# A change to a kernel

A Trainium2 kernel in raw Bass. Each change is traced through the code before it is run; then its result is given, and at the end why.

## The inputs

From the reference program:

~~~python
D_MODEL = 1024
BATCH = 1
SEQ = 512
DEPTH = 2
PLE_DIM = 256
A_HEADS = 8
A_HEAD_DIM = 64
IDX_HEADS = 4
IDX_DIM = 64
TOPK_MAX = 256
B_HEADS = 8
B_NOPE = 64
B_ROPE = 32
B_V = 64
Q_LORA = 384
KV_LORA = 256
C_CH = 512
CONV_W = 31
N_BRANCH = 3
BRANCH_W = 512
FF = (8 * D_MODEL + 3 * 256 - 1) // (3 * 256) * 256
ROPE_THETA = 10000.0
Q_BLOCK = 128
LN_EPS = 1e-5
RMS_EPS = 1e-6
ALPHA = (2 * DEPTH) ** 0.25
OUT_SCALE = (8 * DEPTH) ** -0.25
IN_SIZES = (A_HEADS * A_HEAD_DIM, A_HEAD_DIM, A_HEAD_DIM,
            IDX_HEADS * IDX_DIM, IDX_DIM, IDX_HEADS,
            Q_LORA, KV_LORA, B_ROPE,
            2 * C_CH,
            N_BRANCH * D_MODEL)
IN_SPLITS = tuple(int(v) for v in np.cumsum(IN_SIZES)[:-1])
N_IN = int(sum(IN_SIZES))
kernel_name = "hybrid_dsa_mla_conformer_deepnorm"
_drawn_inputs = setup_inputs
def setup_inputs(seed: int = 0) -> dict:
    key = jax.random.key(seed)
    ks = jax.random.split(key, 24)
    f32 = jnp.float32
    nrm = lambda k, shp, sc: jax.random.normal(k, shp, f32) * sc
    L, D = DEPTH, D_MODEL
    offset = jax.random.randint(ks[2], (BATCH, 1), 0, SEQ, dtype=jnp.int32)
    return {
        "x": nrm(ks[0], (BATCH, SEQ, D), 1.0),
        "p": nrm(ks[1], (DEPTH, BATCH, SEQ, PLE_DIM), 1.0),
        "positions": offset + jnp.arange(SEQ, dtype=jnp.int32)[None, :],
        "w_in": nrm(ks[3], (L, D, N_IN), D ** -0.5),
        "b_gate": nrm(ks[4], (L, N_BRANCH, D), 0.02),
        "q_norm_g": 1.0 + nrm(ks[5], (L, Q_LORA), 0.02),
        "w_uq": nrm(ks[6], (L, Q_LORA, B_HEADS * (B_NOPE + B_ROPE)), Q_LORA ** -0.5),
        "kv_norm_g": 1.0 + nrm(ks[7], (L, KV_LORA), 0.02),
        "w_ukv": nrm(ks[8], (L, KV_LORA, B_HEADS * (B_NOPE + B_V)), KV_LORA ** -0.5),
        "conv_w": nrm(ks[9], (L, CONV_W, C_CH), CONV_W ** -0.5),
        "conv_b": nrm(ks[10], (L, C_CH), 0.02),
        "conv_ln_g": 1.0 + nrm(ks[11], (L, C_CH), 0.02),
        "conv_ln_b": nrm(ks[12], (L, C_CH), 0.02),
        "w_branch": nrm(ks[13], (L, N_BRANCH, BRANCH_W, D), BRANCH_W ** -0.5 * OUT_SCALE),
        "w_out": nrm(ks[14], (L, D, D), D ** -0.5 * OUT_SCALE),
        "ln1_g": 1.0 + nrm(ks[15], (L, D), 0.02),
        "ln1_b": nrm(ks[16], (L, D), 0.02),
        "w_ffn_in": nrm(ks[17], (L, D, 2 * FF), D ** -0.5),
        "w_ffn_out": nrm(ks[18], (L, FF, D), FF ** -0.5 * OUT_SCALE),
        "w_ple_gate": nrm(ks[19], (L, D, D), D ** -0.5),
        "w_ple_proj": nrm(ks[20], (L, PLE_DIM, D), PLE_DIM ** -0.5 * OUT_SCALE),
        "ln2_g": 1.0 + nrm(ks[21], (L, D), 0.02),
        "ln2_b": nrm(ks[22], (L, D), 0.02),
    }
def setup_inputs(seed=0):
    import zlib
    import numpy as np
    out = dict(_drawn_inputs(seed))
    spreads = {}
    factors = {'b_gate': 8.0,
     'q_norm_g': 8.0,
     'w_uq': 3.286,
     'kv_norm_g': 8.0,
     'conv_b': 8.0,
     'conv_ln_g': 8.0,
     'conv_ln_b': 8.0}
    for name, (base, spread) in spreads.items():
        noise = np.random.default_rng([zlib.crc32(name.encode()), seed]).standard_normal(out[name].shape)
        drawn = base * np.exp(spread * noise) if base else spread * noise
        out[name] = __import__('jax').numpy.asarray(drawn.astype(out[name].dtype))
    for name, factor in factors.items():
        out[name] = (out[name] * factor).astype(out[name].dtype)
    return out
~~~

## The kernel

This version passes the check below. Parts that the changes do not touch are left out, as marked.

~~~python
from contextlib import ExitStack
import numpy as np
import concourse.bass as bass
from concourse import mybir
ALU = mybir.AluOpType
ACT = mybir.ActivationFunctionType
F32 = mybir.dt.float32
F32R = mybir.dt.float32r
I32 = mybir.dt.int32
P = 128
D = 1024
S = 512
L = 2
NT = S // P
DK = D // P
PLE = 256
AH, AD = 8, 64
IH, ID = 4, 64
TOPK = min(256, S // 4)
BH, BN, BR, BV = 8, 64, 32, 64
BQ = BN + BR
QL, KVL = 384, 256
CC, CW = 512, 31
CK = CC // P
FF = (8 * D + 3 * 256 - 1) // (3 * 256) * 256
FK = FF // P
THETA = 10000.0
LN_EPS, RMS_EPS = 1e-5, 1e-6
ALPHA = float((2 * L) ** 0.25)
assert TOPK == P
C_QA = 0
C_KA = C_QA + AH * AD
C_VA = C_KA + AD
C_QI = C_VA + AD
C_KI = C_QI + IH * ID
C_WI = C_KI + ID
C_CQ = C_WI + IH
C_CKV = C_CQ + QL
C_KR = C_CKV + KVL
C_CA = C_KR + BR
C_CG = C_CA + CC
C_GATE = C_CG + CC
N_IN = C_GATE + 3 * D
NEG = -1e30
TAKEN = -3e38
TOKEN_GROUPS = [("idx", 452, 2, 4), ("cq", 416, 2, 4), ("ckv", 256, 4, 2), ("qa", 512, 2, 4)]
TOKEN_GROUPS += [("uq", 384, 2, 2)] * 2 + [("ukv", 512, 2, 1)] * 2
GROUP_K = {"idx": DK, "cq": DK, "ckv": DK, "qa": DK, "uq": QL // P, "ukv": KVL // P}
OUTS = NT * len(TOKEN_GROUPS)
G_KI, G_KA, G_VA, G_WI = 256, 320, 384, 448
T_CONV = 14
T_U = T_CONV + 4
T_GATE = T_U + 6 + 4
GATES = 3 * DK
T_BR = T_GATE + GATES
T_OUT = T_BR + 12
T_PP = T_OUT + DK
T_R = T_PP + 4
NR, NG = 2, DK // 2
NS = NG + FK - NR
T_S = T_R + 2 * NR
T_FO = T_S + 2 * NS
PARTS = -(-FK // DK)
TILES = T_FO + PARTS * DK
assert TILES % 4 == 0
TILE = 1024
LEAD = 3
WS = 4
STAT = (0, 6)
FILL, FILL_BANK = ((3, 0, 0), (6, 3, 9)), (7, 4)
FIRST = 452
POOL_OUT = (7, 6)
OUT_ORDER = (0, 1, 7, 2, 6, 3, 4, 5)
EARLY = 2
SQUARES_AT = {4 * PARTS + 1: (0, 1), 4 * PARTS + 2: (2,), 5 * PARTS: (3, 4), 6 * PARTS: (5,), 7 * PARTS: (6,)}
IN_BANK = 5
TOTAL_BANK = (6, 5)
START = 1
# ... lines 79 to 83 left out
NPAR = _at
HALVED = PAR["gq"]
UNITS = 2 * AH * NT
GATE_ORDER = ([(0, n) for n in range(DK)] + [(2, n) for n in range(4)] + [(1, n) for n in range(DK)]
              + [(2, n) for n in range(4, DK)])
TURN_LAG, VALUE_LAG, NORM_LAG = 2, 3, 4
SLOTS = UNITS + VALUE_LAG
PREP = {4 * h - 3: ("B", h) for h in range(1, BH)}
PREP |= {UNITS // 2 + 8 * p - 3: ("A", p) for p in range(AH // 2)}
HEADS = UNITS // NT
PT = 3 * P
Y_SPLIT = {57 + c: c for c in range(4)}
KA_SLOT = 8
SELECT_ROUNDS, SELECT_FRONT = TOPK // 8, 12
SELECT = [(k, part, qt) for k in range(SELECT_ROUNDS) for part in range(2) for qt in range(NT - 1, 0, -1)]
SELECT_LATE = SELECT[6 * SELECT_FRONT:]
LATE_SLOT = 2
KEEP_SLOT = LATE_SLOT + len(SELECT_LATE) // 2
POOL_TAPS = 14
POOL_TAPS_AT = {T_GATE + LEAD + n: range(2 * n, 2 * n + 2) for n in range(POOL_TAPS // 2)}
V_LOW_AT = {T_GATE + LEAD + n: h for h, n in enumerate((2, 3, 5, 6, 7, 9, 10), 1)}
KA_LOW_AT = T_GATE + LEAD + POOL_TAPS // 2
CONV_ORDER = (1, 0, 2, 3)
TAPS = [(j, k) for j in CONV_ORDER for k in range(POOL_TAPS if j == 0 else 0, CW)]
# ... lines 108 to 113 left out
CONV_ADD_AT = {1: T_GATE + 17, 2: T_GATE + 21, 3: T_BR + 2}
SWISH_AT = {3: (0, 1, 2), 4: (3, 4)}
# ... lines 116 to 146 left out
STEPS = attention_steps()
TURN_AT, LOW_AT, BANK_AT = {}, {}, {}
for _kind, _n in STEPS:
    if _kind in ("rope", "prep", "prep keys", "turn", "value"):
        _part = "k" if _kind == "prep keys" else "q" if _kind == "prep" and _n[0] == "B" else ""
        _item = ("prep" if _kind == "prep keys" else _kind, _n, _part)
        BANK_AT[_item] = 2 + len(BANK_AT) % 3
        if _kind != "value":
            TURN_AT[_item] = len(TURN_AT)
        if _item[0] in ("rope", "prep"):
            LOW_AT[_item] = len(LOW_AT)
BANKED = list(BANK_AT)
TURNS, LOWS = len(TURN_AT), len(LOW_AT)
def last_reader(which):
    mixer, n = which
    if mixer == "B":
        return 4 * n - 5 if n >= 2 else None
    return UNITS // 2 + 8 * (n - 2) + 7 if n >= 2 else 4 * (BH - 2 + n) + 3
def ready_at(unit):
    half = UNITS // 2
    return ("prep", ("B", unit // NT), "k") if unit < half else ("prep", ("A", (unit - half) // (2 * NT)), "")
HALF = S // 2
HT = TILE // 2
RING = 2 * WS
KH = DK // 2
FFN_UNITS = []
for _j in range(NS):
    FFN_UNITS += [("a11", _j), ("s3", _j)] + ([("s4", _j - 1)] if _j else [])
    FFN_UNITS += [("s2", _j), ("a12", _j), ("a22", _j), ("s1", _j)]
FFN_UNITS.append(("s4", NS - 1))
UNIT_AT = {u: i for i, u in enumerate(FFN_UNITS)}
NU = len(FFN_UNITS)
LOW_UNITS = [u for u in FFN_UNITS if u[0] not in ("a11", "a12", "a22")]
LOW_UNIT_AT = {u: i for i, u in enumerate(LOW_UNITS)}
NLOW = len(LOW_UNITS)
PRODUCT = {"a11": ("x", 0, 0), "a12": ("x", KH, 0), "s4": ("x", KH, HALF), "s1": ("t", 0, 0), "s3": ("t", 1, 0),
           "s2": ("t", 2, 0), "a22": ("t", 3, 0)}
A_BANK, E_BANK, B_BANK, G_BANK, S1_BANK, S2_BANK, S4_BANK = (0, 1), 2, 3, 4, 5, 6, 7
R_BANKS = ((2, 3), (1, 4))
T3, T2, T4, T1 = 1, 2, 3, 0
T_MADE = {T3: 4, T2: 8, T4: 12, T1: 13}
T_ORDER = (T3, T2, T4, T1)
def ffn_steps():
    act = [(-9, ("t high", T3)), (-8.9, ("t high", T2)), (-8.8, ("gate", 0)), (-4.4, ("gate", 1)), (-1.4, ("t high", T4)),
           (1.2, ("t high", T1)), (10, ("hidden high", 0)), (17, ("hidden high", 1))]
    act += [(1.6 + 0.6 * j, ("bias", j)) for j in range(DK)]
    dve = [(-9, ("t", T3)), (-8.95, ("t", T2)), (-8.9, ("tile low", T_R + 3)), (-8.8, ("t low", T3)),
           (-8.7, ("t low", T2)), (-8.6, ("hidden", 0)), (-6, ("sum3", 0)), (-4.6, ("sum1", 0)), (-3.9, ("sum4", 0)),
           (-1.4, ("t", T4)), (-0.3, ("t", T1)), (-0.2, ("t low", T4)), (-0.1, ("t low", T1)), (1.55, ("hidden", 1)),
           (11, ("hidden low", 0)), (18, ("hidden low", 1))]
    pool = []
    for i, (kind, j) in enumerate(FFN_UNITS):
        act.append((i - (6 if kind in ("a12", "a22") else 5) + 0.5, ("high", i)))
        if kind not in ("a11", "a12", "a22"):
            dve.append((i - 4 + 0.5, ("low", i)))
    for j in range(NS):
        at = {kind: UNIT_AT[(kind, j)] for kind in PRODUCT}
        late = 1 if j < NG else 0
        act += [(at["a11"] + 1, ("m1", j)), (at["s3"] + 1, ("m7", j)), (at["s2"] + 1, ("u2", j)),
                (at["a12"] + 2 + late, ("th first", j)), (at["s4"] + 1, ("th second", j))]
        if j >= NG:
            act += [(at["a22"] + 3, ("high first", j)), (at["s4"] + 3, ("high second", j))]
        dve += [(at["a12"] + 1, ("c11", j)), (at["a22"] + 1, ("c21", j)), (at["s1"] + 1, ("c22", j)),
                (at["a22"] + 2 + late, ("product first", j)), (at["a22"] + 4, ("low first", j)),
                (at["s4"] + 2, ("product second", j)), (at["s4"] + (3 if late else 4), ("low second", j)),
                (at["s2"] - 6, ("sum2", j))]
        if j:
            dve.append((at["a11"] - 1 + 0.6, ("sum4", j)))
        pool += [(at[kind] - 5, ("low", at[kind])) for kind in ("a11", "a12", "a22")]
        if j < NS - 1:
            at = UNIT_AT[("a11", j + 1)]
            dve += [(at - 6 if j else 1.56, ("sum3", j + 1)), (at - 4.4, ("sum1", j + 1))]
    act += [(NU - 6 + 0.6, ("tile", 0)), (NU - 4 + 0.6, ("tile", 1)), (NU - 2 + 0.6, ("tile", 2))]
    return [sorted(steps, key=lambda step: step[0]) for steps in (act, dve, pool)]
FFN_ACT, FFN_DVE, FFN_POOL = ffn_steps()
def raw_count(t):
    if t < T_S + 4:
        return t // 2 + 1
    if t < T_FO:
        return T_S // 2 + (t - T_S) // 4 + 1
    return T_S // 2 + NS // 2 + (t - T_FO) // 2 + 1
RAWS = raw_count(TILES - 1)
SCRATCH_T = 9
SCRATCH = SCRATCH_T + IH * (NT - 1)
FRONT = [("tile", t) for t in range(T_CONV)] + [("scratch", n) for n in range(4)] + [("tile", T_CONV)]
FRONT += [("scratch", n) for n in range(4, SCRATCH_T)] + [("tile", T_CONV + 1)]
for _q, _after in enumerate(([("tile", T_CONV + 2)], [("first half", T_CONV + 3)], [("tile", T_CONV + 3)])):
    FRONT += [("scratch", SCRATCH_T + IH * _q + _h) for _h in range(IH)] + _after
FRONT += [("tile", t) for t in range(T_U, T_GATE)]
CONV_PLACE = {}
for _j in range(CK):
    for _v in range(2):
        CONV_PLACE[(T_CONV if _j < 2 else T_U + 2) + 2 * _j + _v] = (_j, _v)
V_FRONT, V_ATTN, V_CONV, V_LN1, V_LN2 = 128 - len(SELECT_LATE), 109 + len(SELECT_LATE), 5, 22, 22
VS_ATTN = V_FRONT
VS_CONV = VS_ATTN + V_ATTN
VS_LN1 = VS_CONV + V_CONV
VS_FI = VS_LN1 + V_LN1
V_FI = NR + NG + 3 * (NS - NG)
VS_LN2 = VS_FI + V_FI
V_LAYER = VS_LN2 + V_LN2
class Steps:
    def __init__(self, engine, semaphore):
        self.engine, self.semaphore, self.base, self.n = engine, semaphore, 0, 0
    def stage(self, base):
        self.base, self.n = base, 0
    def done(self, instruction):
        instruction.then_inc(self.semaphore, 1)
        self.n += 1
    def wait(self, back=0):
        self.engine.wait_ge(self.semaphore, self.base + (self.n - back))
    def end(self, name, n):
        assert self.n == n, f"{name} has {self.n} steps"
def build(nc, x_t, ple_t, pos, freq, weights, params, out):
    with ExitStack() as ctx:
        BASE = 2176
        def sb(name, offset, shape, dt=F32):
            return nc.alloc_sbuf_tensor_at("sb_" + name, shape, dt, offset=BASE + offset)
        def sem(name):
            return ctx.enter_context(nc.semaphore(name))
# ... lines 267 to 331 left out
        th = sb("th", 78336, [P, 2, S])
# ... lines 333 to 357 left out
        psum = ctx.enter_context(nc.psum_tensor("banks", [P, 8, 512], F32))
        raw_loaded = [sem("raw_loaded0"), sem("raw_loaded1")]
        hi_ready, lo_ready, tile_used = sem("hi_ready"), sem("lo_ready"), sem("tile_used")
# ... lines 361 to 406 left out
        unit_high, unit_low, unit_used = sem("unit_high"), sem("unit_low"), sem("unit_used")
        a11_low = sem("a11_low")
        sum1, sum3, sum2, sum4 = sem("sum1"), sem("sum3"), sem("sum2"), sem("sum4")
# ... lines 410 to 416 left out
        def width(qt):
            return (qt + 1) * P
        def wide(qt):
            return sum(width(q) for q in range(1, qt))
        def gate_at(g, j):
            return (ga, gb)[g][:, j] if g < 2 else gc[j // 4][:, j % 4]
        def conv(j):
            return hconv[:, j, CW - 1:CW - 1 + S]
        def column(name, j):
            return par[:, PAR[name] + j:PAR[name] + j + 1]
        def raw_tile(j, c):
            return wraw2[c][:] if j % 2 else wraw[:, c, :]
        def raw_unit(kind, j):
            if kind in ("a12", "a21"):
                return raw_tile(j, 0)[:, 0:HT] if kind == "a21" else raw_tile(j, 0)[:, HT:TILE]
            if kind in ("a11", "a22"):
                return raw_tile(j, 1)[:, 0:HT] if kind == "a11" else raw_tile(j, 1)[:, HT:TILE]
            if kind == "s3":
                return ring(wl_raw, UNIT_AT[("s3", j)])
            return psum[:, {"s1": S1_BANK, "s2": S2_BANK, "s4": S4_BANK}[kind], :]
        def ring(w, i):
            return w[:, i % RING // 2, i % 2 * HT:i % 2 * HT + HT]
        def turned_blocks(buffer, n):
            qt = n % NT
            return buffer[:, P * qt:P * qt + PT * (qt + 1)].rearrange("p (b q) -> p b q", q=PT)[:, :, 0:P]
        block = ctx.enter_context(nc.Block())
        @block.sync
        def _(sp):
            for t in range(2):
                sp.dma_start(wraw[:, t, :], weights[t]).then_inc(raw_loaded[t], 16)
                for j in range(2 * t, DK if t else 2):
                    sp.dma_start(u[:, j], x_t[:, j]).then_inc(x_loaded[j], 16)
            sp.wait_ge(first_low, 1)
            def load(t, tile):
                sp.wait_ge(lo_ready, tile - 1)
                sp.dma_start(wraw[:, t, :], weights[bass.ds(tile, 1)].rearrange("a p n -> (a p) n")).then_inc(
                    raw_loaded[t], 16)
            def load_block(j, c, layer, tile):
                sp.wait_ge(lo_ready, tile - 3)
                if j >= 2:
                    sp.wait_ge(sum4, layer * NS + (j - 1))
                loaded = (raw_loaded, raw2_loaded)[j % 2][c]
                sp.dma_start(raw_tile(j, c), weights[bass.ds(tile, 1)].rearrange("a p n -> (a p) n")).then_inc(loaded, 16)
            for layer in range(L):
                first = layer * TILES
                with sp.Fori(first // 2 + (layer == 0), (first + T_S) // 2 + 1) as m:
                    for t in range(2):
                        load(t, m * 2 + t)
                for j in range(1, NS + 1):
                    for c in range(2):
                        load_block(j, c, layer, first + T_S + 2 * j + c)
                with sp.Fori((first + T_S) // 2 + NS + 1, (first + TILES) // 2) as m:
                    for t in range(2):
                        load(t, m * 2 + t)
            for k, j in enumerate(OUT_ORDER):
                sp.wait_ge(z_full, k + 1)
                sp.dma_start(out[:, j], u[:, j]).then_inc(out_stored, 16)
            sp.wait_ge(out_stored, 16 * DK)
        @block.gpsimd
        def _(pool):
            nc.gpsimd.memset(ident[:], 0.0).then_inc(zeroed, 1)
            nc.gpsimd.memset(causal[:], 0.0).then_inc(zeroed, 1)
            nc.gpsimd.memset(ones_d[:], 1.0 / D).then_inc(consts_ready, 1)
            nc.gpsimd.memset(eps_ln, LN_EPS).then_inc(consts_ready, 1)
# ... lines 481 to 485 left out
            nc.gpsimd.affine_select(out=causal[:, S - P:S], in_=causal[:, S - P:S], compare_op=ALU.is_ge, fill=NEG,
                                    base=0, pattern=[[-1, P]], channel_multiplier=1).then_inc(consts_ready, 1)
            def low(t, first):
                pool.wait_ge(hi_ready, first + (t + 1))
                nc.gpsimd.tensor_tensor(wl[:, t % WS, :], wraw[:, t % 2, :], wh[:, t % WS, :].bitcast(F32),
                                        ALU.subtract).then_inc(lo_ready, 1)
            pool.wait_ge(hi_ready, 1)
            nc.gpsimd.tensor_tensor(wl[:, 0, FIRST:TILE], wraw[:, 0, FIRST:TILE], wh[:, 0, FIRST:TILE].bitcast(F32),
                                    ALU.subtract).then_inc(lo_ready, 1)
            for k in range(1, WS):
                low(k, 0)
            def tiles(layer, a, b):
                with pool.Fori(layer * TILES // WS + a // WS, layer * TILES // WS + b // WS) as i:
                    for k in range(WS):
                        low(k, i * WS)
            def tap(layer, k):
                product, acc, h, w = yb[:, 2], yb[:, 3], hconv[:, 0, k:k + S], column("cw", k)
                at = layer * (POOL_TAPS - 1) + k
                if k == 0:
                    pool.wait_ge(conv_in, layer * CK + 1)
                    nc.gpsimd.tensor_scalar(acc, h, w, column("cb", 0), ALU.mult, ALU.add).then_inc(tapped, 1)
                    return
                pool.wait_ge(tapped, layer * POOL_TAPS + k)
                nc.gpsimd.tensor_scalar(product, h, w, None, ALU.mult).then_inc(product_ready, 1)
                pool.wait_ge(product_ready, at)
                nc.gpsimd.tensor_tensor(acc, acc, product, ALU.add).then_inc(tapped, 1)
            def add_blocks(total, block, layer, j, ready, base, done):
                pool.wait_ge(ready, base + (j + 1))
                if j > 1:
                    pool.wait_ge(done, layer * (CK - 1) + (j - 1))
                nc.gpsimd.tensor_tensor(total[:], block(0) if j == 1 else total[:], block(j), ALU.add).then_inc(done, 1)
            for layer in range(L):
# ... lines 518 to 559 left out
                pool.wait_ge(r_low, layer + 1)
                pool.wait_ge(lo_ready, first + (T_S - 1))
                for _ in range(1):
                    pool.sem_inc(lo_ready, 1)
                for _, (what, n) in FFN_POOL:
                    kind, j = FFN_UNITS[n]
                    pool.wait_ge(unit_high, layer * NU + (n + 1))
                    nc.gpsimd.tensor_tensor(ring(wl, n), raw_unit(kind, j), ring(wh, n).bitcast(F32),
                                            ALU.subtract).then_inc(a11_low if kind == "a11" else lo_ready, 1)
                tiles(layer, T_FO, TILES)
            pool.wait_ge(u_ready, L * 16 + 2)
# ... lines 571 to 577 left out
        def logit(n):
            k = n - SCRATCH_T
            return NT - 1 - k // IH, k % IH
# ... lines 581 to 590 left out
        def _(act):
# ... lines 592 to 597 left out
            nc.scalar.activation(warm, eps_ln, ACT.Copy).then_inc(warmed, 1)
            def high(t, first):
                act.wait_ge(tile_used, first + (max(t - WS + 1, 0) + START))
                act.wait_ge(raw_loaded[t % 2], 16 * (first // TILES * RAWS + raw_count(t)))
                nc.scalar.activation(wh[:, t % WS, :], wraw[:, t % 2, :], ACT.Copy).then_inc(hi_ready, 1)
            def gate(t, first, bank, dst, bias, done):
                act.wait_ge(tile_used, first + (t + 1 + START))
                nc.scalar.activation(dst, psum[:, bank, :], ACT.Tanh, scale=0.5, bias=bias).then_inc(done, 1)
            def attention(layer, first):
                units, turns = layer * UNITS, layer * TURNS
                def arrived(kind, n, part=""):
                    act.wait_ge(turned, turns + (TURN_AT[(kind, n, part)] + 1))
                def rope_keys():
                    arrived("rope", 0)
                    bank = BANK_AT[("rope", 0, "")]
                    nc.scalar.activation(k_h[BN:BQ, 0, :], psum[BN:BQ, bank, :], ACT.Copy).then_inc(rope_high, 1)
                    nc.scalar.activation(k_h[BN:BQ, 1, :], psum[BN:BQ, bank, :], ACT.Copy).then_inc(turn_out, 1)
                def prepare(which):
                    mixer, n = which
                    if last_reader(which) is not None:
                        act.wait_ge(score_ready, units + (last_reader(which) + 1))
                    part = "q" if mixer == "B" else ""
                    arrived("prep", which, part)
                    bank = BANK_AT[("prep", which, part)]
                    if mixer == "A":
                        nc.scalar.activation(q_h[0:AD, n % 2, :], psum[0:AD, bank, :], ACT.Copy)
                        nc.scalar.activation(q_l[AD:P, n % 2, :], psum[AD:P, bank, :], ACT.Copy).then_inc(turn_out, 1)
                    else:
                        nc.scalar.activation(q_h[0:BQ, n % 2, :], psum[0:BQ, bank, :], ACT.Copy).then_inc(turn_out, 1)
                def prepare_keys(which):
                    n = which[1]
                    arrived("prep", which, "k")
                    bank = BANK_AT[("prep", which, "k")]
                    nc.scalar.activation(k_h[0:BN, n % 2, :], psum[0:BN, bank, :], ACT.Copy).then_inc(turn_out, 1)
                    nc.scalar.activation(ukv_r[:, :, n * P:n * P + BN], ukv[:, :, n * P + BN:n * P + P],
                                         ACT.Copy).then_inc(v_high, 1)
                def exponentials(n):
                    w = width(n % NT)
                    act.wait_ge(masked, units + (n + 1))
                    nc.scalar.activation(pbuf[:, n % 3, 0:w], pbuf[:, n % 3, 0:w], ACT.Exp, scale=-1.0,
                                         bias=nmax[:, n % 4:n % 4 + 1],
                                         accum_out=psums[:, n % 8:n % 8 + 1]).then_inc(exp_ready, 1)
                def probabilities(n):
                    p = pbuf[:, n % 3, 0:width(n % NT)]
                    act.wait_ge(rinv_ready, units + (n + 1))
                    nc.scalar.activation(p, p, ACT.Copy, scale=rinv[:, n % 2:n % 2 + 1]).then_inc(prob_ready, 1)
                def turned_probabilities(n):
                    qt, head = n % NT, n // NT
                    arrived("turn", n)
                    if head >= 2:
                        act.wait_ge(value_ready, layer * HEADS + (head - 1))
                    dst = turned_blocks(pt_h[n // NT % 2], n)
                    src = psum[:, BANK_AT[("turn", n, "")], 0:width(qt)].rearrange("p (b q) -> p b q", q=P)
                    nc.scalar.activation(dst, src, ACT.Copy).then_inc(turn_out, 1)
                def value_part(hd):
                    act.wait_ge(value_ready, layer * HEADS + (hd + 1))
                    if hd >= 1:
                        act.wait_ge(value_out, layer * HEADS + hd)
                    own, other = (slice(0, AD), slice(AD, P))[::1 if hd % 2 == 0 else -1]
                    nc.scalar.activation(low_part[own, :], psum[other, BANK_AT[("value", hd, "")], :],
                                         ACT.Copy).then_inc(part_out, 1)
# ... lines 659 to 690 left out
            def squares(layer, n, j):
                x0 = layer * 16 + 8 * n
                if j < 4:
                    act.wait_ge(shifted, layer * 8 + (4 * n + j + 1))
                else:
                    act.wait_ge(u_ready, x0 + (j + 1 + 2))
                if j >= 3:
                    act.wait_ge(sq_summed, layer * 14 + (7 * n + (j - 2 if j <= IN_BANK else j - 1)))
                dst = sums[n][:, 1] if j == 0 else sq[n][:, j % 2] if j < IN_BANK else psum[:, 0, :]
                nc.scalar.activation(dst, u[:, j], ACT.Square).then_inc(squared, 1)
            def deviation(layer, n):
                act.wait_ge(warmed, layer * 2 + (n + 1 + START))
                nc.scalar.activation(warm, eps_ln, ACT.Sqrt).then_inc(warmed, 1)
                act.wait_ge(var_ready, layer * 2 + (n + 1))
                nc.scalar.activation(var4, var4, ACT.Sqrt, bias=eps_ln).then_inc(sd_ready, 1)
            def norm_high(layer, n, j):
                act.wait_ge(z_ready, layer * 16 + (8 * n + j + 1))
                nc.scalar.activation(xh[:, j], u[:, j], ACT.Identity,
                                     bias=column(("l1b", "l2b")[n], j)).then_inc(x_high, 1)
            def input_high(j):
                act.wait_ge(x_loaded[j], 16)
                nc.scalar.activation(xh[:, j], u[:, j], ACT.Copy).then_inc(x_high, 1)
# ... lines 713 to 724 left out
            for layer in range(L):
# ... lines 726 to 796 left out
                def swish(j):
                    if j < CK:
                        act.wait_ge(z_conv, layer * CK + (j + 1))
                        if j >= 2:
                            act.wait_ge(y2_ready, layer * CK + (j - 1))
                        nc.scalar.activation(th_z[j % 2][:], conv(j), ACT.Tanh, scale=0.5).then_inc(th_ready, 1)
                    if j >= 1:
                        act.wait_ge(y2_ready, layer * CK + j)
                        nc.scalar.activation(yh[2][:, j - 1], conv(j - 1), ACT.Copy, scale=0.5).then_inc(y_high, 1)
                for q in range(12):
                    high(T_BR + q + LEAD, first)
                    if q == 1:
                        act.wait_ge(stat_ready, layer * 2 + 2)
                        nc.scalar.activation(rstd_c[:], psum[:, 1, :], ACT.Sqrt, scale=float(D // CC),
                                             bias=eps_ln).then_inc(sd_c, 1)
                    if q in SWISH_AT:
                        for j in SWISH_AT[q]:
# ... lines 814 to 822 left out
                def scale(j):
                    if j >= 4:
                        act.wait_ge(residual_ready, layer * DK + (j - 3))
                    nc.scalar.activation(psum[:, 4 + j % 4, :], xh[:, j].bitcast(F32), ACT.Copy,
                                         scale=ALPHA).then_inc(scaled, 1)
# ... lines 828 to 839 left out
                def embedding_out(q):
                    act.wait_ge(tile_used, first + (T_PP + q + 1 + START))
                    for c in range(2):
                        nc.scalar.activation(pp[:, 2 * q + c], psum[:, 4 + 2 * (q % 2) + c, :], ACT.Copy,
                                             scale=0.5).then_inc(pp_out, 1)
# ... lines 845 to 850 left out
                def ffn(what, n):
                    at = layer * NS
                    used = layer * NU + 1
                    if what == "high":
# ... lines 855 to 859 left out
                        if kind in ("a11", "a12", "a22"):
                            c = 0 if kind == "a12" else 1
                            if j % 2:
                                act.wait_ge(raw2_loaded[c], 16 * (layer * NS // 2 + (j + 1) // 2))
                            else:
                                act.wait_ge(raw_loaded[c], 16 * (layer * RAWS + raw_count(T_S + 2 * j + c)))
                        else:
                            act.wait_ge({"s1": sum1, "s2": sum2, "s3": sum3, "s4": sum4}[kind], at + (j + 1))
                            if kind == "s2" and j == 0:
                                act.wait_ge(sum4, at + 1)
                        nc.scalar.activation(ring(wh, n), raw_unit(kind, j), ACT.Copy).then_inc(unit_high, 1)
                    elif what == "tile":
# ... lines 872 to 875 left out
                    elif what == "t high":
                        act.wait_ge(t_made, layer * T_MADE[T1] + T_MADE[n])
                        nc.scalar.activation(t_hi[:, n], t_raw[:, n], ACT.Copy,
                                             scale=-1.0 if n in (T2, T4) else 1.0).then_inc(t_high, 1)
                    elif what == "bias":
                        act.wait_ge(x_ready, layer * 16 + (DK + n + 1))
                        act.wait_ge(t_made, layer * T_MADE[T1] + T_MADE[T1])
                        nc.scalar.activation(u[:, n], u[:, n], ACT.Identity, bias=column("l1b", n)).then_inc(x_raw, 1)
                    elif what == "gate":
                        gate(T_R + 2 * n, first, R_BANKS[n][0], th[:, n, :], 0.0, ffn_th)
                    elif what == "hidden high":
                        act.wait_ge(ffn_s, layer * NR + (n + 1))
                        nc.scalar.activation(hh[:, n, :], th[:, n, :], ACT.Copy, scale=0.5).then_inc(ffn_high, 1)
                    elif what == "m1":
                        act.wait_ge(unit_used, used + UNIT_AT[("a11", n)])
                        if at + n > 0:
                            act.wait_ge(c11_ready, at + n)
                        nc.scalar.activation(m1[:], psum[:, A_BANK[n % 2], 0:HALF], ACT.Copy).then_inc(m1_copied, 1)
                    elif what == "m7":
                        act.wait_ge(unit_used, used + UNIT_AT[("s3", n)])
                        if at + n > 0:
                            act.wait_ge(c22_ready, at + n)
                        nc.scalar.activation(m7[:], psum[:, E_BANK, 0:HALF], ACT.Copy).then_inc(m7_copied, 1)
                    elif what == "u2":
                        act.wait_ge(unit_used, used + UNIT_AT[("s2", n)])
                        if at + n > 0:
                            act.wait_ge(c21_ready, at + n)
# ... lines 903 to 908 left out
                    elif what == "th second" and n < NG:
                        act.wait_ge(c22_ready, at + (n + 1))
                        act.wait_ge(unit_used, used + UNIT_AT[("s4", n)])
                        nc.scalar.activation(psum[:, A_BANK[n % 2], :], psum[:, A_BANK[n % 2], :], ACT.Tanh,
                                             scale=0.5).then_inc(th_second, 1)
# ... lines 914 to 919 left out
                    elif what == "high first":
                        act.wait_ge(product_first, at + (n + 1))
                        if n == NS - 2:
                            act.wait_ge(lo_ready, first + (T_S + 2 * NS - 1))
                            act.wait_ge(sum4, layer * NS + NS)
                        nc.scalar.activation(hh[:, n - NG + NR, 0:HALF], psum[:, G_BANK, 0:HALF], ACT.Copy,
                                             scale=-0.5).then_inc(high_first, 1)
                    elif what == "th second":
                        act.wait_ge(unit_used, used + UNIT_AT[("s4", n)])
                        nc.scalar.activation(th_half[1], psum[:, A_BANK[n % 2], 0:HALF], ACT.Tanh,
                                             scale=0.5).then_inc(th_second, 1)
# ... lines 931 to 934 left out
                def high_tile(t):
                    act.wait_ge(raw_loaded[t % 2], 16 * (layer * RAWS + raw_count(t)))
                    nc.scalar.activation(wh[:, t % WS, :], wraw[:, t % 2, :], ACT.Copy).then_inc(hi_ready, 1)
# ... lines 938 to 968 left out
        def _(pe):
            def three(out, wh_, wl_, xh_, xl_, start, stop, onto=False):
                nc.tensor.matmul(out, wh_, xh_, start=start, stop=False, skip_group_check=onto)
                nc.tensor.matmul(out, wh_, xl_, start=False, stop=False, skip_group_check=onto)
                return nc.tensor.matmul(out, wl_, xh_, start=False, stop=stop, skip_group_check=onto)
            def arrived(t, first):
                pe.wait_ge(lo_ready, first + (t + 1))
            def project(t, first, src_h, src_l, nk, outs, ready=None, ks=None, waits=True):
                ks = range(nk) if ks is None else ks
# ... lines 978 to 1050 left out
            def attention(layer, first):
                units, turns = layer * UNITS, layer * TURNS
                def bank_for(kind, n, part=""):
                    at = BANKED.index((kind, n, part))
                    if at >= 3:
                        before = BANKED[at - 3]
                        if before in LOW_AT:
                            pe.wait_ge(qk_low, layer * LOWS + (LOW_AT[before] + 1))
                        elif before in TURN_AT:
                            pe.wait_ge(prob_low, units + (before[1] + 1))
                        else:
                            pe.wait_ge(value_out, layer * HEADS + (before[1] + 1))
                    return BANK_AT[(kind, n, part)]
                def turn_blocks(kind, n, part, blocks, rows):
                    bank = bank_for(kind, n, part)
                    for b, src in enumerate(blocks):
                        last = nc.tensor.transpose(psum[0:rows, bank, b * P:b * P + P], src, ident[:])
                    last.then_inc(turned, 1)
                def prepare(which):
                    mixer, n = which
                    if mixer == "B":
                        turn_blocks("prep", which, "q", [uq[:, b, n * BQ:n * BQ + BQ] for b in range(NT)], BQ)
                    else:
                        if n == 0:
                            pe.wait_ge(roped_q, layer * 2 + 2)
                        turn_blocks("prep", which, "", [h_qa[:, b, n * P:n * P + P] for b in range(NT)], P)
# ... lines 1077 to 1142 left out
            def down(t, part, first, bank, start, stop):
                arrived(t, first)
                blocks = min(DK, FK - part * DK)
                for b in range(blocks):
                    k, c = part * DK + b, slice(b * P, b * P + P)
                    last = three(psum[:, bank, :], wh[:, t % WS, c], wl[:, t % WS, c], hh[:, k], hl[:, k],
                                 start and b == 0, stop and b == blocks - 1)
                last.then_inc(tile_used, 1)
            def shift(layer, n):
                pe.wait_ge(shift_sum, layer * 2 + (n + 1))
                nc.tensor.matmul(psum[:, 0, :], ones_d[:], sums[n][:, 0], start=True, stop=True).then_inc(shift_ready, 1)
            def fill(n, bank):
                for _ in range(n):
                    nc.tensor.matmul(psum[:, bank, 0:P], ones_d[:], ident[:], start=True, stop=True)
            def norm(layer, n, before=None, between=None):
                mean, scale, by_mean, by_square = [psum[:, b, :] for b in (STAT[n], STAT[n] + 1, STAT[n] + 1, 2)]
                def by_token(bank, block):
                    for b in range(NT):
                        last = nc.tensor.matmul(bank[:, b:b + 1], block[:, b * P:b * P + P], ones_d[:, 0:1], start=True,
                                                stop=True)
                    return last
# ... lines 1164 to 1198 left out
            for layer in range(L):
# ... lines 1200 to 1238 left out
                def merged_block(kk):
                    pe.wait_ge(merged_low, layer * DK + (kk + 1))
                def side_by_side(t, bank, src_h, src_l, ready):
                    for c in range(2):
                        arrived(t + c, first)
                    for kk in range(DK):
                        ready(kk)
                        cols = slice(kk * P, kk * P + P)
                        for c in range(2):
                            last = three(psum[:, bank + c, :], wh[:, (t + c) % WS, cols], wl[:, (t + c) % WS, cols],
                                         src_h[:, kk], src_l[:, kk], kk == 0, kk == DK - 1)
                            if kk == DK - 1:
                                last.then_inc(tile_used, 1)
# ... lines 1252 to 1254 left out
                            pe.wait_ge(u_ready, layer * 16 + 2)
                            side_by_side(T_OUT, 2, mh, ml, merged_block)
                        continue
                    pe.wait_ge(u_ready, layer * 16 + (k + 1))
                    project(T_OUT + k, first, mh, ml, DK, [2 + k % 2])
                    if k == 3:
                        shift(layer, 0)
                norm(layer, 0, lambda: embedding(0, 0, layer, first), lambda: embedding(0, 1, layer, first))
                for q in range(1, 4):
                    for c in range(2):
                        embedding(q, c, layer, first)
                def x_block(kk):
                    pe.wait_ge(x_ready, layer * 16 + (DK + kk + 1))
                side_by_side(T_R, R_BANKS[0][0], xh, xl, x_block)
                pe.wait_ge(pp_out, layer * DK + DK)
                for c in range(2):
                    if c == 1:
                        pe.wait_ge(r_low, layer + 1)
                    project(T_R + 2 + c, first, xh, xl, DK, [R_BANKS[1][c]], waits=c == 0)
                def unit(i):
                    kind, j = FFN_UNITS[i]
                    at = layer * NS + j
                    source, k0, token = PRODUCT[kind]
                    if kind in ("a12", "a22"):
                        arrived(T_S + 2 * j + (kind == "a22"), first)
                    elif kind == "a11":
                        pe.wait_ge(a11_low, at + 1)
                    else:
                        pe.wait_ge(unit_low, layer * NLOW + (LOW_UNIT_AT[(kind, j)] + 1))
                    if j == 0 and source == "t":
                        pe.wait_ge(t_low, layer * 4 + (T_ORDER.index(k0) + 1))
                    if kind == "a11" and j == 1:
                        pe.wait_ge(ffn_s, layer * NR + NR)
                    elif kind == "a11" and j >= NG + 2:
                        pe.wait_ge(h_done, layer * FK + (NR + j - 2 - NG + 1))
                    elif kind == "a11" and j >= 2:
                        pe.wait_ge(gated, layer * NG + (j - 1))
                    elif kind == "s3":
                        if j == 0:
                            pe.wait_ge(ffn_s, layer * NR + 1)
                        else:
                            pe.wait_ge(c21_ready, at)
                    elif kind == "s4":
                        pe.wait_ge(c22_ready, at + 1)
                    elif kind == "s2":
                        pe.wait_ge(m1_copied, at + 1)
                    elif kind == "a12":
                        if j == 0:
                            pe.wait_ge(ffn_s, layer * NR + 1)
# ... lines 1304 to 1323 left out
                for j in range(DK):
                    pe.wait_ge(u_ready, layer * 16 + (DK + j + 1))
                    if j < 2:
                        pe.wait_ge((c21_ready, c11_ready)[j], layer * NS + NS)
                    for part in range(PARTS):
                        pe.wait_ge(h_done, layer * FK + min(DK * (part + 1), FK))
# ... lines 1330 to 1336 left out
        def _(dve):
# ... lines 1338 to 1411 left out
            def attention(layer, last_conv_input):
# ... lines 1413 to 1427 left out
                def inverse(n):
                    dve.wait_ge(exp_ready, units + (n + 1))
                    if n >= 2:
                        dve.wait_ge(prob_ready, units + (n - 1))
                    v.reciprocal(rinv[:, n % 2:n % 2 + 1], psums[:, n % 8:n % 8 + 1]).then_inc(rinv_ready, 1)
                def turned_lows(n):
                    qt = n % NT
                    dve.wait_ge(turn_out, turns + (TURN_AT[("turn", n, "")] + 1))
                    if n >= NT:
                        dve.wait_ge(value_ready, layer * HEADS + n // NT)
                    src = psum[:, BANK_AT[("turn", n, "")], 0:width(qt)].rearrange("p (b q) -> p b q", q=P)
                    v.tensor_tensor(turned_blocks(pt_l, n), src, turned_blocks(pt_h[n // NT % 2], n).bitcast(F32),
                                    ALU.subtract).then_inc(prob_low, 1)
                def combine(hd):
                    dve.wait_ge(part_out, layer * HEADS + (hd + 1))
                    rows = slice(AD * (hd % 2), AD * (hd % 2) + AD)
                    if hd == BH:
                        dve.wait_ge(tapped, layer * POOL_TAPS + POOL_TAPS)
                    y = (yb if hd < BH else ya)[rows, hd // 2 % 4, :]
                    v.tensor_tensor(y, psum[rows, BANK_AT[("value", hd, "")], :], low_part[rows, :],
                                    ALU.add).then_inc(value_out, 1)
# ... lines 1449 to 1521 left out
                steps.end("V_ATTN", V_ATTN)
            def norm(layer, n, start, tile):
                x0, g, b = layer * 16 + 8 * n, ("l1g", "l2g")[n], ("l1b", "l2b")[n]
                last = n == 1 and layer == L - 1
                total, squares = sums[n][:, 0], sums[n][:, 1]
                def arrive(j):
                    if n == 0:
                        dve.wait_ge(residual_ready, layer * DK + (j + 1))
                    dve.wait_ge(tile_used, first + (tile(j) + 1 + START))
                    v.tensor_tensor(u[:, j], u[:, j], psum[:, 2 + j % 2, :], ALU.add).then_inc(u_ready, 1)
                def add_square(j):
                    dve.wait_ge(squared, x0 + (j + 1))
                    if j > 1:
                        dve.wait_ge(sq_summed, layer * 14 + (7 * n + j - 1))
                    block = sq[n][:, j % 2] if j < IN_BANK else psum[:, 0, :]
                    v.tensor_tensor(squares, squares, block, ALU.add).then_inc(sq_summed, 1)
# ... lines 1538 to 1576 left out
                def center(j):
                    steps.done(v.tensor_tensor(u[:, j], u[:, j], mean, ALU.subtract))
# ... lines 1579 to 1616 left out
            for layer in range(L):
# ... lines 1618 to 1646 left out
                def rope_queries(k):
                    x = h_qa[:, :, 256 * k:256 * k + 256].rearrange("p t (h d) -> p t h d", h=4)
                    rope(x, 4, AD // 2, 0, x, roped_q, layer * 2 + (k + 1))
                rope_queries(0)
                def c_lows(n):
                    dve.wait_ge(scratch_act, layer * SCRATCH + (n + 1))
                    v.scalar_tensor_tensor(cl[:, n - 4], psum[:, n % 4, :], column("gq", n - 4),
                                           ch[:, n - 4].bitcast(F32), ALU.mult, ALU.subtract).then_inc(c_low, 1)
                def conv_input(j):
                    dve.wait_ge(conv_th, layer * CK + (j + 1))
                    dve.wait_ge(tile_used, first + ((T_CONV if j < 2 else T_U + 2) + 2 * j + 2 + START))
                    v.scalar_tensor_tensor(hconv[:, j, CW - 1:CW - 1 + S], th_conv[:, j % 2], 1.0,
                                           psum[:, 7 if j < 2 else 1, :],
                                           ALU.add, ALU.mult).then_inc(conv_in, 1)
# ... lines 1661 to 1731 left out
                def standardise(j):
                    steps.done(v.tensor_tensor(conv(j), conv(j), rstd_c[:], ALU.mult))
                    steps.wait()
                    v.tensor_scalar(conv(j), conv(j), column("clg", j), column("clb", j), ALU.mult,
                                    ALU.add).then_inc(z_conv, 1)
                def swish(j):
                    if j < CK:
                        dve.wait_ge(th_ready, layer * CK + (j + 1))
                        v.scalar_tensor_tensor(conv(j), th_z[j % 2][:], 1.0, conv(j), ALU.add,
                                               ALU.mult).then_inc(y2_ready, 1)
                    if j >= 1:
                        dve.wait_ge(y_high, layer * 12 + (8 + j))
                        v.scalar_tensor_tensor(yl[2][:, j - 1], conv(j - 1), 0.5,
                                               yh[2][:, j - 1].bitcast(F32), ALU.mult, ALU.subtract).then_inc(y_low, 1)
# ... lines 1746 to 1761 left out
                def residual(j):
                    if j < DK:
                        dve.wait_ge(scaled, layer * DK + (j + 1))
                        v.scalar_tensor_tensor(u[:, j], xl[:, j].bitcast(F32), ALPHA, psum[:, 4 + j % 4, :], ALU.mult,
                                               ALU.add).then_inc(residual_ready, 1)
# ... lines 1767 to 1773 left out
                def ffn(what, n):
# ... lines 1775 to 1789 left out
                    elif what == "t" and n == T2:
                        dve.wait_ge(t_made, made + T_MADE[T3])
                        for k in range(KH):
                            v.scalar_tensor_tensor(t_raw[:, T2, k], u[:, k, first_half], column("l1b", k),
# ... lines 1794 to 1832 left out
                        v.tensor_tensor(raw_unit("s3", j), raw_unit("a11", j), raw_unit("a21", j),
                                        ALU.add).then_inc(sum3, 1)
# ... lines 1835 to 1837 left out
                        v.tensor_tensor(raw_unit("s1", n), raw_unit("a22", n), raw_unit("a21", n),
                                        ALU.add).then_inc(sum1, 1)
# ... lines 1840 to 1844 left out
                        v.tensor_tensor(raw_unit("s2", n), raw_unit("s1", n), raw_unit("a11", n),
                                        ALU.add).then_inc(sum2, 1)
# ... lines 1847 to 1850 left out
                        v.tensor_tensor(raw_unit("s4", n), raw_unit("s2", n), raw_unit("a12", n),
                                        ALU.add).then_inc(sum4, 1)
# ... lines 1853 to 1925 left out
def padded(tiles):
    return np.concatenate([tiles, np.zeros(tiles.shape[:2] + (TILE - tiles.shape[2],), tiles.dtype)], axis=2)
def token_tiles(w, ncol, nk):
    k = w.shape[0] // P
    rows = np.zeros((k // nk, P, nk, TILE // nk), w.dtype)
    rows[:, :, :, 0:ncol] = w.reshape(k // nk, nk, P, ncol).transpose(0, 2, 1, 3)
    return rows.reshape(k // nk, P, TILE)
def feature_tiles(w, ncol):
    k = w.shape[0] // P
    return w.reshape(k, P, -1, ncol).transpose(2, 1, 0, 3).reshape(-1, P, k * ncol)
def weight_tiles(w_in, w_uq, w_ukv, w_branch, w_out, w_ffn_in, w_ffn_out, w_ple_gate, w_ple_proj):
    def cols(a, b):
        return w_in[:, a:b]
# ... lines 1939 to 1962 left out
        (a11, a12), (a21, a22) = [np.split(block, 2, axis=2) for block in pair]
# ... lines 1964 to 1970 left out
_OUT = (P, DK, S)
def kernel(x, p, positions, w_in, b_gate, q_norm_g, w_uq, kv_norm_g, w_ukv, conv_w, conv_b, conv_ln_g, conv_ln_b,
# ... lines 1973 to 1975 left out
    def arr(a):
        return np.ascontiguousarray(np.asarray(a))
    def columns(a):
        return arr(a).reshape(-1, P).T
# ... lines 1980 to 2000 left out
    args = [nc.dram_tensor(n, a.shape, mybir.dt.from_np(a.dtype), kind="ExternalInput").ap()
            for n, a in arrays.items()]
    args.append(nc.dram_tensor("out", _OUT, F32, kind="ExternalOutput").ap())
# ... lines 2004 to 2008 left out
~~~

## The check

Each version is built for the chip and then run in the instruction-level simulator with its race detector on. The run must end, and the outputs must be finite and agree with the reference within bounds. A version can fail by a data race, a semaphore race, a deadlock, NaN or inf, wrong values, a read of memory that it has not written, or a refusal by the build. The simulator fills memory that was never written with NaN and refuses most reads of bytes that still belong to an earlier tile.

## Change 1, to the kernel above

~~~diff
--- before.py
+++ after.py
@@ -169,16 +169,17 @@
 HT = TILE // 2
 RING = 2 * WS
 KH = DK // 2
-FFN_UNITS = []
-for _j in range(NS):
-    FFN_UNITS += [("a11", _j), ("s3", _j)] + ([("s4", _j - 1)] if _j else [])
-    FFN_UNITS += [("s2", _j), ("a12", _j), ("a22", _j), ("s1", _j)]
+FFN_UNITS = [("a11", 0), ("a12", 0), ("a11", 1), ("a12", 1), ("s3", 0), ("s2", 0), ("a22", 0), ("s1", 0), ("s3", 1),
+             ("s4", 0), ("s2", 1), ("a22", 1), ("s1", 1)]
+for _j in range(2, NS):
+    FFN_UNITS += [("a11", _j), ("s3", _j), ("s4", _j - 1), ("s2", _j), ("a12", _j), ("a22", _j), ("s1", _j)]
 FFN_UNITS.append(("s4", NS - 1))
 UNIT_AT = {u: i for i, u in enumerate(FFN_UNITS)}
 NU = len(FFN_UNITS)
 LOW_UNITS = [u for u in FFN_UNITS if u[0] not in ("a11", "a12", "a22")]
 LOW_UNIT_AT = {u: i for i, u in enumerate(LOW_UNITS)}
 NLOW = len(LOW_UNITS)
+TILE_UNIT_AT = {u: i for i, u in enumerate(u for u in FFN_UNITS if u[0] in ("a12", "a22"))}
 PRODUCT = {"a11": ("x", 0, 0), "a12": ("x", KH, 0), "s4": ("x", KH, HALF), "s1": ("t", 0, 0), "s3": ("t", 1, 0),
            "s2": ("t", 2, 0), "a22": ("t", 3, 0)}
 A_BANK, E_BANK, B_BANK, G_BANK, S1_BANK, S2_BANK, S4_BANK = (0, 1), 2, 3, 4, 5, 6, 7
@@ -187,12 +188,13 @@
 T_MADE = {T3: 4, T2: 8, T4: 12, T1: 13}
 T_ORDER = (T3, T2, T4, T1)
 def ffn_steps():
-    act = [(-9, ("t high", T3)), (-8.9, ("t high", T2)), (-8.8, ("gate", 0)), (-4.4, ("gate", 1)), (-1.4, ("t high", T4)),
-           (1.2, ("t high", T1)), (10, ("hidden high", 0)), (17, ("hidden high", 1))]
-    act += [(1.6 + 0.6 * j, ("bias", j)) for j in range(DK)]
+    act = [(-9, ("t high", T3)), (-8.9, ("t high", T2)), (-8.8, ("gate", 0)), (-4.4, ("gate", 1)), (2.4, ("t high", T4)),
+           (3.2, ("t high", T1)), (10, ("hidden high", 0)), (17, ("hidden high", 1))]
+    act += [(4.1 + 0.6 * j, ("bias", j)) for j in range(DK)]
     dve = [(-9, ("t", T3)), (-8.95, ("t", T2)), (-8.9, ("tile low", T_R + 3)), (-8.8, ("t low", T3)),
-           (-8.7, ("t low", T2)), (-8.6, ("hidden", 0)), (-6, ("sum3", 0)), (-4.6, ("sum1", 0)), (-3.9, ("sum4", 0)),
-           (-1.4, ("t", T4)), (-0.3, ("t", T1)), (-0.2, ("t low", T4)), (-0.1, ("t low", T1)), (1.55, ("hidden", 1)),
+           (-8.7, ("t low", T2)), (-8.6, ("hidden", 0)), (-6, ("sum3", 0)), (-4.6, ("sum1", 0)), (-4, ("sum2", 0)),
+           (-3.9, ("sum4", 0)), (0.3, ("hidden", 1)), (1.6, ("t", T4)), (2.1, ("t", T1)), (2.3, ("t low", T4)),
+           (3.2, ("t low", T1)), (3.55, ("sum3", 1)), (3.6, ("sum1", 1)), (5.6, ("sum2", 1)), (10.5, ("c11", 1)),
            (11, ("hidden low", 0)), (18, ("hidden low", 1))]
     pool = []
     for i, (kind, j) in enumerate(FFN_UNITS):
@@ -203,19 +205,21 @@
         at = {kind: UNIT_AT[(kind, j)] for kind in PRODUCT}
         late = 1 if j < NG else 0
         act += [(at["a11"] + 1, ("m1", j)), (at["s3"] + 1, ("m7", j)), (at["s2"] + 1, ("u2", j)),
-                (at["a12"] + 2 + late, ("th first", j)), (at["s4"] + 1, ("th second", j))]
+                (at["a22"] + 2 if j < NG else at["a12"] + 2, ("th first", j)), (at["s4"] + 1, ("th second", j))]
         if j >= NG:
             act += [(at["a22"] + 3, ("high first", j)), (at["s4"] + 3, ("high second", j))]
-        dve += [(at["a12"] + 1, ("c11", j)), (at["a22"] + 1, ("c21", j)), (at["s1"] + 1, ("c22", j)),
+        if j != 1:
+            dve.append((at["a12"] + 1, ("c11", j)))
+        dve += [(at["a22"] + 1, ("c21", j)), (at["s1"] + 1, ("c22", j)),
                 (at["a22"] + 2 + late, ("product first", j)), (at["a22"] + 4, ("low first", j)),
-                (at["s4"] + 2, ("product second", j)), (at["s4"] + (3 if late else 4), ("low second", j)),
-                (at["s2"] - 6, ("sum2", j))]
+                (at["s4"] + 2, ("product second", j)), (at["s4"] + (3 if late else 4), ("low second", j))]
         if j:
-            dve.append((at["a11"] - 1 + 0.6, ("sum4", j)))
+            dve.append((at["s4"] - 9.4, ("sum4", j)))
+        if j >= 2:
+            dve.append((at["s2"] - 6, ("sum2", j)))
         pool += [(at[kind] - 5, ("low", at[kind])) for kind in ("a11", "a12", "a22")]
-        if j < NS - 1:
-            at = UNIT_AT[("a11", j + 1)]
-            dve += [(at - 6 if j else 1.56, ("sum3", j + 1)), (at - 4.4, ("sum1", j + 1))]
+        if j >= 2:
+            dve += [(at["a11"] - 6, ("sum3", j)), (at["a11"] - 4.4, ("sum1", j))]
     act += [(NU - 6 + 0.6, ("tile", 0)), (NU - 4 + 0.6, ("tile", 1)), (NU - 2 + 0.6, ("tile", 2))]
     return [sorted(steps, key=lambda step: step[0]) for steps in (act, dve, pool)]
 FFN_ACT, FFN_DVE, FFN_POOL = ffn_steps()
@@ -452,8 +456,11 @@
                 sp.dma_start(wraw[:, t, :], weights[bass.ds(tile, 1)].rearrange("a p n -> (a p) n")).then_inc(
                     raw_loaded[t], 16)
             def load_block(j, c, layer, tile):
-                sp.wait_ge(lo_ready, tile - 3)
-                if j >= 2:
+                if j < 2:
+                    sp.wait_ge(lo_ready, tile - 3)
+                else:
+                    before = TILE_UNIT_AT[(("a12", "a22")[c], j - 2)]
+                    sp.wait_ge(lo_ready, layer * TILES + (T_S + before + 1))
                     sp.wait_ge(sum4, layer * NS + (j - 1))
                 loaded = (raw_loaded, raw2_loaded)[j % 2][c]
                 sp.dma_start(raw_tile(j, c), weights[bass.ds(tile, 1)].rearrange("a p n -> (a p) n")).then_inc(loaded, 16)
@@ -1276,7 +1283,7 @@
                     at = layer * NS + j
                     source, k0, token = PRODUCT[kind]
                     if kind in ("a12", "a22"):
-                        arrived(T_S + 2 * j + (kind == "a22"), first)
+                        arrived(T_S + TILE_UNIT_AT[(kind, j)], first)
                     elif kind == "a11":
                         pe.wait_ge(a11_low, at + 1)
                     else:
~~~

### Trace

1. The hunks in order.
   - `FFN_UNITS` is reordered for j = 0, 1. This moves the ring slots of `wl`, `wh` and `wl_raw`, and adds `TILE_UNIT_AT`.
   - The `act` and `dve` start lists move `t`, `bias`, `hidden 1`, `sum3`, `sum1`, `sum2` and `c11` of the first blocks.
   - The per-block list changes `th first`, `c11`, `sum4`, `sum2`, `sum3` and `sum1`. These touch PSUM banks 3 to 7 and the semaphores `sum1` to `sum4`.
   - `load_block` waits on `lo_ready` by tile-unit rank (`wraw`, `wraw2`).
   - PE `unit` waits on `lo_ready` by the same rank.

2. Constants. FF = 2816, FK = 22, NS = 24, T_R = 76, T_S = 80, T_FO = 128, TILES = 152. The new unit indices are a11_0 0, a12_0 1, a11_1 2, a12_1 3, s3_0 4, s2_0 5, a22_0 6, s1_0 7, s3_1 8, s4_0 9, s2_1 10, a22_1 11, s1_1 12, a11_2 13, s3_2 14, s4_1 15, s2_2 16, and at the end s4_23 167. NU stays 168. The order within `LOW_UNITS` is s3_0, s2_0, s1_0, s3_1, s4_0, s2_1, s1_1 as before, so `unit_low` counts keep their meaning.

3. Do the `lo_ready` counts match? Pool keys are a11_0 -5, a12_0 -4, a11_1 -3, a12_1 -2, a22_0 1, a22_1 6. Only a12 and a22 increment `lo_ready`, starting from 80 after the `sem_inc`, giving 81, 82, 83, 84. PE waits for 80 + rank + 1 with ranks 0, 1, 2, 3, the same numbers. For j ≥ 2 the ranks are 2j and 2j + 1; the last, a22_23, is 47 and its count is 128. Closed.

4. Can a DMA overwrite a raw tile still in use? For j = 2, c = 0 waits for 81 (a12_0 low) and c = 1 for 83 (a22_0 low). Pool emits a11_0 first, and the wait `sum4 >= layer * NS + (j - 1)` follows sum3, sum1 and sum2 of that block. For j = 3 the counts are 82 and 84. For j = 24 they are 125 and 126, the old `tile - 3` values. Each reader is covered, so the loads hold.

5. Ring slots. s3_0 moves to slot 4, which is half of tile slot 2, last held by T_R + 2. s3_1 moves to slot 0, held by a11_0. `sum3` writes `ring(wl_raw, ...)`; the waits before it lie in left-out `ffn` lines, so whether they follow `UNIT_AT` is not shown. PE's T_R + 2 needs no later DVE step, so such a wait would end. The point stays open.

6. Does the early order stall?
   - PE a11_1 waits `ffn_s` for both R blocks, and `hidden 1` now runs on DVE at 0.3.
   - `m1` 1 on ACT at 3 waits `c11_ready >= 1`, DVE at 2; ahead of that on DVE are the s3_0 and s2_0 lows, whose highs are at -0.5 and 0.5.
   - `t high` T4 (2.4) follows `t` T4 (1.6). `t high` T1 (3.2) follows `t` T1 (2.1). `t low` T1 (DVE 3.2) needs only that.
   - a22_0 and s1_0 need T4 and T1, and come at units 6 and 7.

   The printed waits form no cycle. The a12 wait for j ≥ 1 and the body of `c11` are left out, so whether bank 3 or the c11 result is safe is not shown.

7. PSUM sums. `raw_unit` puts s1 in bank 5, s2 in bank 6 and s4 in bank 7. Is each old value consumed before the new one is written? DVE does low s1_0 at 3.5 before `sum1` 1 at 3.6, low s2_0 at 1.5 before `sum2` 1 at 5.6, and low s4_0 at 5.5 before `sum4` 1 at 5.6. Each low subtracts `wh`, so its high is already done. In DVE's issue order the overwrites close for j = 1; whether DVE also waits for each low before the sum is on left-out lines. For j = 2, low s1_1 at 8.5 precedes `sum1` at 8.6, and low s2_1 at 6.5 precedes `sum2` at 10.

8. Do ACT and DVE read one sum bank at once? The Trainium skill's PSUM page says two engines on one bank and quadrant collide even when both read.
   - Bank 5: `sum2` reads s1, and ACT's s1 high comes after its s2 high, which waits for `sum2`. For block 1 the keys are 5.5 and then 7.5. Closed.
   - Bank 6: `sum4` on DVE reads `raw_unit("s2", n)`, and ACT's s2 high reads the same bank. For j = 0 the printed lines `if kind == "s2" and j == 0:` and `act.wait_ge(sum4, at + 1)` order them. For other j, ACT waits only for `sum2 >= at + (j + 1)`.

9. What ordered bank 6 for j ≥ 1 before? Old s2_1 was unit 9: high on ACT at 4.5, low on DVE at 5.5, `sum4` 1 at 6 - 0.4 = 5.6. The low needs the high's result, so `sum4` followed ACT's read through DVE's own order. New j = 2: s2_2 is 16, its low is at 12.5, and `sum4` is at 22 - 9.4 = 12.6. The order is kept, and it repeats every seven units up to j = 23.

10. New j = 1. s2_1 is unit 10, so its high is at 5.5 and its low at 6.5. `sum2` 1 is at 5.6, and `sum4` 1 is at 15 - 9.4 = 5.6. The sort is stable and `sum2` stands earlier in the list, so DVE issues `sum2` 1, `sum4` 1, then low s2_1. Once `sum2` has counted 2, ACT may copy bank 6 into `wh` while DVE reads bank 6 for `sum4` 1. All 128 partitions take part in both. ACT's guard does not cover j = 1, and the low that used to separate the two now comes later.

11. Could a hidden line close it? The lines just before the `sum4` instruction are left out; a wait there on `unit_high` for s2 would order the two reads, and no printed line does. The special wait for j = 0 shows that this pair needs ordering wherever `sum4` runs ahead of the s2 low, and block 1 has now joined that case.

12. Remaining places. `c11` 1 at 10.5 is after `product first` 0 at 9. `m1` 2 at 14 waits `c11_ready >= 2`. `m7` 1 at 9 waits for `c22` 0 at 8. `bias` n waits for all of `t_made`, so the t blocks have read `u` first. No second fault is shown.

13. Weighing. The load and tile counts are exact, and no cycle is visible. The fault met on the printed lines is the unordered pair in bank 6, ACT's s2_1 high against DVE's `sum4` 1, a PSUM bank conflict. The ring wait of step 5 and the bank-3 order of step 6 are only open questions. The forecast is a data race, with doubt because a left-out wait could order the pair.

Verdict before the run: it fails with a data race (chance of passing: 40 in 100).

### Result

The version failed with a data race.

~~~text
PsumBankConflict: PSUM bank conflict (core 0): DVE READ(banks) and the earlier Activation READ(banks) both use PSUM bank 6, partitions 0-31, and nothing orders them: the earlier instruction is Activation instruction #519 and engine DVE is only synchronized with Activation instructions through #515.
Prior Instruction I-2576 : ACT Activation wait:S[sum2]>=2 out=[dt.float32r@sb_wh_52_set+1024:[[4096, 128], [1, 512]]] in=[dt.float32@banks_set+3072:[[4096, 128], [1, 512]], 0, 1, 0] func=ActivationFunctionType.Copy  update:S[unit_high]++1
Current Instruction I-19422 : DVE TensorTensor wait:S[unit_low]>=5 out=[dt.float32@banks_set+3584:[[4096, 128], [1, 512]]] in=[dt.float32@banks_set+3072:[[4096, 128], [1, 512]], dt.float32@sb_wraw2a_124_set+512:[[1024, 128], [1, 512]]] op=AluOpType.add  update:S[sum4]++1
~~~

## Trying a fix

Step 10 found it: Activation #519, which waits `sum2` >= 2, is the high of ("s2", 1). The DVE add with `unit_low` >= 5 that increments `sum4` is ("sum4", 1). Both read bank 6. The `sum4` guard for j = 0 must cover j = 1, counting `at + (j + 1)`.

~~~diff
--- before.py
+++ after.py
@@ -873,6 +873,6 @@
                         else:
                             act.wait_ge({"s1": sum1, "s2": sum2, "s3": sum3, "s4": sum4}[kind], at + (j + 1))
-                            if kind == "s2" and j == 0:
-                                act.wait_ge(sum4, at + 1)
+                            if kind == "s2" and j < 2:
+                                act.wait_ge(sum4, at + (j + 1))
                         nc.scalar.activation(ring(wh, n), raw_unit(kind, j), ACT.Copy).then_inc(unit_high, 1)
                     elif what == "tile":
~~~

ACT copies s2_1 only after `sum4` 1 completes. That sum, at 5.6 on DVE, needs the s4_0 low at 5.5, whose high ACT issues at 4.5, before the s2_1 high at 5.5, and DVE reaches the sum before the s2_1 low. The printed waits therefore form no cycle. Blocks from j = 2 keep the low before the sum. The main risk is a hidden second fault, in bank 3 or in the left-out `c11` waits. Chance of passing: 77 in 100.

The patched version deadlocked.

~~~text
DeadlockException: Deadlock detected!
simulate(): machine quiescent with 32 timeline(s) still parked — deadlock:
  core 0 I-10984: parked on DeviceAcquire { device: Engine { engine: PE, component: WAIT_STAGE }, role: OTHER, parts: DeviceParts { mask: 65535, mode: 0 } }
  core 0 I-10984: parked on SemWait { wait: SyncWait { sync_type: semaphore, id: 211, ant_name: Some("h_done"), wait_mode: sem_ge_imm, wait_value: Some(20), wait_reg: None }, receive_overhead_ns: 29 }
  core 0 I-10985: parked on DeviceAcquire { device: Engine { engine: PE, component: WAIT_STAGE }, role: OTHER, parts: DeviceParts { mask: 65535, mode: 0 } }
  core 0 I-10986: parked on DeviceAcquire { device: Engine { engine: PE, component: WAIT_STAGE }, role: OTHER, parts: DeviceParts { mask: 65535, mode: 0 } }
[cut]
~~~

### A second try, on top of the first

The first fault is gone; one that it hid now shows. PE's wait for `h_done` >= 20 fits ("a11", 23): 2 + 23 - 2 - 4 + 1. It needs block 21, whose ("low second", 21) stands on DVE at 155 + 4 = 159. The new key `at["s4"] - 9.4` assumes s4 nine units after a11, but s4_23 is only seven after: 167 against 160. So ("sum4", 23) moved from 159.6 to 157.6. The first message shows ("sum4", 1) waiting for the s4_0 low (`unit_low` >= 5); ("sum4", 23) likely waits likewise for the s4_22 low, which stands on DVE at 158.5, behind it. DVE would block itself. The s2_23 low, at 159.5, was overtaken too. A repair must key `sum4` by a11 from j = 2 and keep 5.6 for j = 1.

~~~diff
--- before.py
+++ after.py
@@ -215,5 +215,5 @@
                 (at["s4"] + 2, ("product second", j)), (at["s4"] + (3 if late else 4), ("low second", j))]
         if j:
-            dve.append((at["s4"] - 9.4, ("sum4", j)))
+            dve.append((at["a11"] - 0.4 if j >= 2 else 5.6, ("sum4", j)))
         if j >= 2:
             dve.append((at["s2"] - 6, ("sum2", j)))
~~~

For j = 2 to 22 the key keeps its value, and j = 1 stays at 5.6 behind `sum2` 1. Only `sum4` 23 moves, to 159.6, behind the s4_22 low at 158.5, `low second` 21 at 159 and the s2_23 low at 159.5. ACT needs `sum4` 24 only at 161. The order of the last block is the original one again. What remains is a hidden fault in the tail or at the start of the second layer. Chance of passing: 90 in 100.

The patched version passed the check.

The run confirms both hunks together; the version was not run on a chip. The key without the guard was never run. The patch cures both faults, but ACT's copy of s2_1 can no longer run ahead of `sum4` 1. The first forecast's "Blocks from j = 2 keep the low before the sum" is false for j = 23. Neither "must" holds: a key after 6.5 orders block 1 too, and only block 23 needed a new key.

## Why change 1 failed

The rule that decides the race is in the message and in the Trainium skill's PSUM page: ScalarE and VectorE reads of one bank and quadrant that nothing orders can collide, even read against read, and may return wrong data. Before the change, DVE's own order protected block 1: the s2_1 low at 5.5, which needs ACT's high, came ahead of `sum4` 1 at 5.6. A chip would be exposed if the reads overlap; not run there.

The second fault has another rule: DVE issues its steps in order, so a step that waits for a count which a later DVE step raises never ends, and everything behind it stays unissued. Before the change `sum4` was keyed from a11, which kept it behind the previous block's s4 low in every block, the last included. The wait of `sum4` 23 stands on a left-out line and the cut message shows only PE, so that this step blocked DVE is inferred from the wait of `sum4` 1; the passing run, in which that key alone moved, agrees.

The trace in hindsight. The forecast was right, by the true cause. Step 10 decided it: keys 5.6 against 6.5, and ACT's guard for j = 0 only.

The slots of step 5 are right: `ring` slot 4 is the first half of tile slot 2, to which T_R + 2 = 78 maps by `t % WS`, and s3_1 has 8 % 8 = 0.

Step 9 is false where it says that the order repeats up to j = 23: the last block has no following block's units between a11_23 and s4_23. Step 12's "No second fault is shown" is false too. The run of the failing version stopped at block 1, before this fault could show; the first try's run reached it as a deadlock, and the patched version puts `sum4` 23 behind both lows.

Step 11's hidden line, a left-out wait on `unit_high`, is settled: the message shows `sum4` 1 waiting for `unit_low` >= 5, with DVE synchronized with Activation only through #515, so nothing ordered it after #519. The open points of steps 5 and 6 rest on left-out lines; the patched version keeps the same unit order, and the check found nothing there.

To carry over. When units that share a PSUM bank are reordered, recompute the sort keys of each pair of engines that read or write that bank, since a DVE step that used to follow a low may now precede it and lose its only order after the ACT copy. When a key is measured from another unit, recompute it for the last block as well, where the distance differs and a step can land ahead of the one it waits for.
